# A change to a kernel

A Trainium2 kernel in Tile. Each change is traced through the code before it is run; then its result is given, and at the end why.

## The inputs

From the reference program:

~~~python
D_MODEL = 1024
BATCH = 1
SEQ = 1024
DEPTH = 1
HEAD_DIM = 64
SSM_WIDTH = 3 * D_MODEL // 8
FFT_WIDTH = D_MODEL // 4
ATT_WIDTH = D_MODEL - SSM_WIDTH - FFT_WIDTH
SSM_GROUP = 16
SSM_GROUPS = SSM_WIDTH // SSM_GROUP
SSM_STATE = 64
FFT_HEADS = FFT_WIDTH // HEAD_DIM
N_Q_HEADS = ATT_WIDTH // HEAD_DIM
N_KV_HEADS = 2
GQA_GROUP = N_Q_HEADS // N_KV_HEADS
KV_WIDTH = N_KV_HEADS * HEAD_DIM
IN_WIDTH = SSM_WIDTH + FFT_WIDTH + ATT_WIDTH + 2 * KV_WIDTH
WINDOW = 128
BLOCK = 128
KV_SPAN = 3 * BLOCK
D_FF = ((8 * D_MODEL // 3 + 255) // 256) * 256
DT_MIN = 1e-3
DT_MAX = 1e-1
RMS_EPS = 1e-6
NEG_INF = -1e30
N_BRANCHES = 4
BRANCH_WIDTH = D_MODEL // N_BRANCHES
LRU_CONV = 4
LRU_BLOCKS = 8
LRU_BLOCK = BRANCH_WIDTH // LRU_BLOCKS
LRU_C = 8.0
POOL_WINDOWS = (2, 4, 8, 16)
POOL_GROUP = BRANCH_WIDTH // len(POOL_WINDOWS)
HGRN_HEADS = 4
HGRN_DK = BRANCH_WIDTH // HGRN_HEADS
HGRN_DV = BRANCH_WIDTH // HGRN_HEADS
HGRN_CHUNK = 64
SCONV_WIDTH = 3
D_FF_2 = 4 * D_MODEL
def setup_inputs(seed=0):
    out = dict(first_inputs(seed))
    for name, value in second_inputs(seed + 1).items():
        if name != "x":
            out[name + "_2"] = value
    return out
def setup_inputs(seed=0):
    import zlib
    import numpy as np
    out = dict(_drawn_inputs(seed))
    spreads = {}
    factors = {'lam_re': 200.0,
     'conv_b': 8.0,
     'lru_b_a_2': 64.0,
     'lru_b_x_2': 30.236,
     'hgrn_norm_2': 14.111,
     'lam_im': 64.0,
     'log_dt': 45.984,
     'b_re': 45.0,
     'b_im': 46.184,
     'c_re': 44.528,
     'c_im': 43.184,
     'lru_conv_b_2': 4.29,
     'pool_scale_2': 3.91}
    for name, (base, spread) in spreads.items():
        noise = np.random.default_rng([zlib.crc32(name.encode()), seed]).standard_normal(out[name].shape)
        drawn = base * np.exp(spread * noise) if base else spread * noise
        out[name] = jnp.asarray(drawn.astype(out[name].dtype))
    for name, factor in factors.items():
        out[name] = (out[name] * factor).astype(out[name].dtype)
    return out
~~~

## The kernel

This version passes the check below. Parts that the changes do not touch are left out, as marked.

~~~python
import math
from contextlib import ExitStack
import numpy as np
import concourse.bacc as bacc
import concourse.bass as bass
import concourse.tile as tile
from concourse import mybir
from concourse.bass_utils import run_bass_kernel_spmd
F32 = mybir.dt.float32
F32R = mybir.dt.float32r
I32 = mybir.dt.int32
BF16 = mybir.dt.bfloat16
AF = mybir.ActivationFunctionType
ALU = mybir.AluOpType
PSUM = bass.MemoryType.PSUM
DRAM = bass.MemoryType.DRAM
P = 128
T = 1024
H = 512
KT = 8
EPS = 1e-6
NG = 24
MAGIC = 12582912.0
# ... lines 24 to 31 left out
PC = {}
# ... lines 33 to 42 left out
NPC = _n
class K:
    pass
def drive(*streams):
    live = [[g, float(n), 0.0, None] for g, n in streams]
    while live:
# ... lines 49 to 51 left out
        try:
            c = next(s[0])
        except StopIteration:
            live.remove(s)
            continue
        if callable(c):
            s[3] = c
        else:
            s[2] += c
def finish(gen):
    drive((gen, 1.0))
class Tagged:
    def __init__(self, pool, bufs):
        self.pool, self.bufs = pool, bufs
    def tile(self, shape, dt, tag, name):
        return self.pool.tile(shape, dt, tag=tag, bufs=self.bufs[tag], name=name)
class Cut:
    def __init__(self, t):
        self.t, self.n = t, 0
    def tile(self, shape, dt, tag=None, name=None):
        o, self.n = self.n, self.n + shape[1]
        t = self.t[:, o:o + shape[1]]
        return t if dt == F32 else t.bitcast(dt)
    def next(self, n):
        return lambda: self.tile([P, n], F32)
def rr(ap):
    return ap.bitcast(F32)
class Weights:
    AHEAD = 1
    def __init__(self, k, src, n, first=0):
        self.k, self.src, self.n = k, src, n
        self.loaded = self.pos = first
        self.parts = {}
    def _prep(self, i, room=None):
        nc, pool = self.k.nc, self.k.wp
        r = pool.tile([P, KT, P], F32, tag="raw", bufs=2, name=f"wraw{i}")
        nc.sync.dma_start(out=r, in_=self.src[i])
        if room:
            hi, lo = (room(F32R).rearrange("p (m c) -> p m c", c=P) for _ in range(2))
        else:
            hi = pool.tile([P, KT, P], F32R, tag="whi", bufs=3, name=f"whi{i}")
            lo = pool.tile([P, KT, P], F32R, tag="wlo", bufs=3, name=f"wlo{i}")
        nc.scalar.copy(hi, r)
        nc.vector.tensor_tensor(out=lo, in0=r, in1=rr(hi), op=ALU.subtract)
        self.parts[i] = (hi, lo)
    def next(self, n=1, room=None):
        while self.loaded < min(self.pos + n + self.AHEAD, self.n):
            self._prep(self.loaded, room if self.pos + 2 <= self.loaded < self.pos + n else None)
            self.loaded += 1
        out = [self.parts.pop(self.pos + j) for j in range(n)]
        self.pos += n
        return out if n > 1 else out[0]
def mm3(nc, ps, rhs, halves, first=True, last=True):
    cut = lambda h: h if isinstance(h, slice) else S2H[h]
    n = len(rhs)
    for i, (wh, wl, xh, xl) in enumerate(rhs):
        a, z = first and i == 0, last and i == n - 1
        for h in halves:
            nc.tensor.matmul(ps(h), lhsT=wh, rhs=xh[:, cut(h)], start=a, stop=False)
        for h in halves:
            nc.tensor.matmul(ps(h), lhsT=wh, rhs=xl[:, cut(h)], start=False, stop=False)
        for h in halves:
            nc.tensor.matmul(ps(h), lhsT=wl, rhs=xh[:, cut(h)], start=False, stop=z)
def lin(k, ps, wsub, act, halves=(0, 1)):
    hi, lo = wsub
    mm3(k.nc, ps,
        [(hi[:, i], lo[:, i], act[0][i], act[1][i]) for i in range(KT)], halves)
def new_act(k):
    hi = [k.ap.tile([P, T], F32R, tag=f"ah{i}", name=f"acth{i}") for i in range(KT)]
    lo = [k.ap.tile([P, T], F32R, tag=f"al{i}", name=f"actl{i}") for i in range(KT)]
    return hi, lo
def split(k, hi, lo, x):
    k.nc.scalar.copy(hi, x)
    k.nc.vector.tensor_tensor(out=lo, in0=x, in1=rr(hi), op=ALU.subtract)
def rsqrt(V, r, ms, t):
    M, Ad = ALU.mult, ALU.add
    V.tensor_scalar(out=r.bitcast(I32), in0=ms.bitcast(I32), scalar1=-0.5, scalar2=float(0x5F3759DF), op0=M, op1=Ad)
    for _ in range(3):
        newton(V, r, ms, t)
def newton(V, r, ms, t):
    M, Ad = ALU.mult, ALU.add
    V.scalar_tensor_tensor(out=t, in0=r, scalar=-0.5, in1=r, op0=M, op1=M)
    V.tensor_tensor(out=t, in0=t, in1=ms, op=M)
    V.scalar_tensor_tensor(out=r, in0=t, scalar=1.5, in1=r, op0=Ad, op1=M)
def row_rstd(k, srcs):
    nc, V = k.nc, k.nc.vector
    n = len(srcs)
    st = k.sm.tile([P, 4, 2], F32, tag="st", bufs=4, name="st")
    ss, ms, r, t = (st[:, j, 0:n] for j in range(4))
    for j, s in enumerate(srcs):
        nc.scalar.activation(k.bd["junk"](), s, AF.Square, accum_out=ss[:, j:j + 1])
    nc.scalar.activation(t, ss, AF.Sqrt, scale=1.0 / T, bias=k.eps)
    V.tensor_scalar(out=ms, in0=ss, scalar1=1.0 / T, scalar2=EPS, op0=ALU.mult, op1=ALU.add)
    V.reciprocal(out=r, in_=t)
    newton(V, r, ms, t)
    return r
def post_pair(k, ys, xs, gg, dst):
    nc, V = k.nc, k.nc.vector
    r = row_rstd(k, ys)
    for j, y in enumerate(ys):
        V.scalar_tensor_tensor(out=y, in0=y, scalar=r[:, j:j + 1], in1=gg, op0=ALU.mult, op1=ALU.mult)
        V.tensor_tensor(out=y, in0=y, in1=xs[j], op=ALU.add)
        nc.sync.dma_start(out=dst[j], in_=y)
def scaled_T(k, ys, ps_of):
    nc = k.nc
    r = row_rstd(k, ys)
    dg = []
    for j in range(2):
        dg.append(k.bd["dg"]())
        nc.scalar.mul(dg[j], k.ident, r[:, j:j + 1])
    for q in range(2):
        ps = ps_of()
        for i in range(4):
            kt = 4 * q + i
            for j in range(2):
                nc.tensor.matmul(ps[:, i, j * P:(j + 1) * P], lhsT=ys[j][:, kt * P:(kt + 1) * P], rhs=dg[j], start=True, stop=True)
        for i in range(4):
            yield 4 * q + i, ps[:, i]
def pre_pair(k, ys, pr, A, sh, act):
    nc, V = k.nc, k.nc.vector
    o = slice(pr * 256, pr * 256 + 256)
    for kt, ps in scaled_T(k, ys, lambda: k.pmm.tile([P, 4, 256], F32, tag="pmm", name="ps_tr")):
        hi, lo = act[0][kt][:, o], act[1][kt][:, o]
        a = A[:, kt:kt + 1]
        if sh is None:
            nc.scalar.activation(hi, ps, AF.Copy, scale=a)
            V.scalar_tensor_tensor(out=lo, in0=ps, scalar=a, in1=rr(hi), op0=ALU.mult, op1=ALU.subtract)
        else:
            u = k.bd["u"]()
            nc.scalar.activation(u, ps, AF.Identity, scale=a, bias=sh[:, kt:kt + 1])
            split(k, hi, lo, u)
class Boundary:
    def __init__(self, k, src, dst, gg, A, sh, act):
        self.k, self.src, self.dst, self.gg_row, self.A, self.sh, self.act = k, src, dst, gg, A, sh, act
        self.xs = {}
    def load(self, tt):
        if tt < 8:
            self.xs[tt] = self.k.bd["xl"]()
            self.k.nc.sync.dma_start(out=self.xs[tt], in_=self.src[tt])
    def start(self):
        self.gg = self.k.bd["gg"]()
        self.k.nc.sync.dma_start(out=self.gg, in_=self.gg_row)
        self.load(0)
        self.load(1)
    def row(self, Y, tt):
# ... lines 197 to 199 left out
        elif tt % 2:
            t = (tt - 1, tt)
        else:
            return
        ys = [Y[i] for i in t]
        post_pair(k, ys, [self.xs[i] for i in t], self.gg, [self.dst[i] for i in t])
        for i in t:
            self.load(i + 2)
        if self.act is not None:
            pre_pair(k, ys, tt // 2, self.A, self.sh, self.act)
def rows(k, parts, lhs, tt, ps, start=True, stop=True):
    nc = k.nc
    o = slice(tt * P, (tt + 1) * P)
    n = len(parts)
    for i in range(n):
        a, z = start and i == 0, stop and i == n - 1
        wh, wl = (a_.rearrange("p m c -> p (m c)") for a_ in parts[i])
        xh, xl = (a_[:, o] for a_ in lhs[i])
        for c in range(2):
            nc.tensor.matmul(ps[c], lhsT=xh, rhs=wh[:, S2H[c]], start=a, stop=False)
        for c in range(2):
            nc.tensor.matmul(ps[c], lhsT=xh, rhs=wl[:, S2H[c]], start=False, stop=False)
        for c in range(2):
            nc.tensor.matmul(ps[c], lhsT=xl, rhs=wh[:, S2H[c]], start=False, stop=z)
def rows_sum(k, ps, y, first):
    for c in range(2):
        o = y[:, S2H[c]]
        if first:
            k.nc.scalar.copy(o, ps[c])
        else:
            k.nc.vector.tensor_tensor(out=o, in0=o, in1=ps[c], op=ALU.add)
def row_halves(k):
    return [k.psm.tile([P, H], F32, tag="psm", name="ps_row") for _ in range(2)]
def row_pair(k):
    p = k.pmm.tile([P, T], F32, tag="pmm", name="ps_rows")
    return [p[:, S2H[c]] for c in range(2)]
def rows_group(k, w, lhs, Y, first, bnd=None, n_early=0):
    n = len(lhs)
    parts = w.next(n, k.bd["spare"] if n > 2 else None)
    if bnd is not None:
        bnd.start()
    early = {}
    for tt in range(n_early):
        early[tt] = (row_halves if tt < 2 else row_pair)(k)
        rows(k, parts[:2], lhs[:2], tt, early[tt], stop=False)
    for tt in range(8):
        if tt in early:
            ps = early[tt]
            rows(k, parts[2:], lhs[2:], tt, ps, start=False)
        else:
            ps = row_halves(k)
            rows(k, parts, lhs, tt, ps)
        rows_sum(k, ps, Y[tt], first)
        if bnd is not None:
            bnd.row(Y, tt)
def halves(k, w, act, n=2):
    ws = w.next(n)
    ps = [[k.psm.tile([P, H], F32, tag="psm", name="ps_half") for _ in range(2)] for _ in range(n)]
    for o, h in ((slice(0, 512), 0), (slice(512, 768), 1), (slice(768, 1024), 1)):
        for t in range(n):
            lin(k, lambda _: ps[t][h][:, o.start - h * H:o.stop - h * H], ws[t], act, (o,))
    return ps
def ffn(k, w, n_groups, up, bnd):
    Y = [k.t4.tile([P, T], F32, tag="y4", bufs=KT, name=f"y{m}") for m in range(8)]
    pend = None
    for G in range(n_groups):
        g = [tuple(k.t4.tile([P, T], F32R, tag="g4", bufs=8, name=n) for n in ("ghi", "glo")) for _ in range(2)]
        up(G, g)
        if pend is not None and G < n_groups - 1:
            rows_group(k, w, pend, Y, G == 1)
            pend = None
        pend = (pend or []) + g
    rows_group(k, w, pend, Y, False, bnd, 3)
def ffn1(k, w, act, bnd):
# ... lines 274 to 288 left out
    def up(G, g):
        for j in range(2):
            f = 2 * G + j
            cg, cv = (k.t4.tile([P, T], F32, tag="c4", bufs=4, name=n) for n in ("cg", "cv"))
            if f == 0:
                pg, pv = halves(k, w, act)
            else:
                pg, pv = ([k.pmm.tile([P, T], F32, tag="pmm", name=n)] for n in ("ps_g", "ps_v"))
# ... lines 297 to 304 left out
def ffn2(k, w, act, bnd):
    nc, V = k.nc, k.nc.vector
    def up(G, g):
        first = halves(k, w, act) if G == 0 else None
        for j in range(2):
            r = k.t4.tile([P, T], F32, tag="c4", bufs=4, name="rl")
            if G == 0:
                ps = first[j]
            else:
                ps = [k.pmm.tile([P, T], F32, tag="pmm", name="ps_u")]
# ... lines 315 to 321 left out
def gemv1(k, i, r):
    nc = k.nc
    nc.sync.dma_start(out=r, in_=k.A["wa"][i])
    nc.vector.tensor_tensor_reduce(out=r, in0=r, in1=k.crow, scale=1.0, scalar=0.0, op0=ALU.mult, op1=ALU.add,
                                   accum_out=k.mod[:, i:i + 1])
def mod_rest(k, room):
    V = k.nc.vector
    for i in range(16, 48):
        gemv1(k, i, room(i))
        yield 1.0
    V.tensor_tensor(out=k.mod[:, 16:48], in0=k.mod[:, 16:48], in1=k.pcall("b_ada")[:, 16:48], op=ALU.add)
    V.tensor_tensor(out=k.cols[:, 8:16], in0=modcol(k, 2), in1=k.pcall("g_post_mix"), op=ALU.mult)
    V.scalar_tensor_tensor(out=k.cols[:, 16:24], in0=modcol(k, 4), scalar=1.0, in1=k.pcall("g_pre_ffn"), op0=ALU.add, op1=ALU.mult)
    V.tensor_tensor(out=k.cols[:, 24:32], in0=modcol(k, 5), in1=k.pcall("g_post_ffn"), op=ALU.mult)
    for j, o in ((0, 8), (1, 24)):
        k.nc.sync.dma_start(out=k.rows[j:j + 1].rearrange("a (m p) -> p (a m)", p=P), in_=k.cols[:, o:o + 8])
def modcol(k, i):
    return k.mod[:, 8 * i:8 * i + 8]
def small_exp(k, pool, x, shape, tag, minus_one=False):
    nc, V = k.nc, k.nc.vector
    mk = lambda n: pool.tile(shape, F32, tag=f"{tag}_{n}", name=f"{tag}_{n}")
    n, f, p, e = mk("n"), mk("f"), mk("p"), mk("e")
    ei = pool.tile(shape, I32, tag=f"{tag}_i", name=f"{tag}_i")
# ... lines 345 to 367 left out
NS = 48
def s5_tables(k, sp, tmp):
    nc, V = k.nc, k.nc.vector
    s = sp.tile([P, 3, NS], F32, name="s5s")
    nc.sync.dma_start(out=s, in_=k.A["s5s"].rearrange("p a g d -> p a (g d)"))
    lr, li, ld = s[:, 0], s[:, 1], s[:, 2]
    mk = lambda n, shape=(P, NS): sp.tile(list(shape), F32, name="s5_" + n)
# ... lines 375 to 381 left out
    def reduce(o, n):
        V.tensor_scalar(out=n, in0=o, scalar1=INV2PI, scalar2=MAGIC, op0=M, op1=Ad)
        V.tensor_scalar(out=n, in0=n, scalar1=MAGIC, scalar2=None, op0=Su)
        for c in (C2PI_1, C2PI_2, C2PI_3):
            V.scalar_tensor_tensor(out=o, in0=n, scalar=-c, in1=o, op0=M, op1=Ad)
        V.tensor_scalar(out=o, in0=o, scalar1=3.1415925, scalar2=-3.1415925, op0=ALU.min, op1=ALU.max)
# ... lines 388 to 402 left out
    are, aim = mk("are"), mk("aim")
# ... lines 404 to 408 left out
    u0, u1 = (tmp.tile([P, 8, NS], F32, tag="t2", name=f"s5_u{j}") for j in (0, 1))
    def cmul(ore, oim, a, b, t0, t1):
        tt(t0, a[0], b[0], M)
        tt(t1, a[1], b[1], M)
        tt(ore, t0, t1, Su)
        tt(t0, a[0], b[1], M)
        tt(t1, a[1], b[0], M)
        tt(oim, t0, t1, Ad)
# ... lines 417 to 439 left out
    q = [sp.tile([P, NS, 8], F32, name=f"s5_q{c}") for c in (0, 1)]
# ... lines 441 to 451 left out
    e = [sp.tile([P, NS, 8], F32, name=f"s5_e{c}") for c in (0, 1)]
# ... lines 453 to 455 left out
        pr, pi = (v(pw[:, c], d)[:, :, es] for c in (0, 1))
# ... lines 457 to 460 left out
    return dict(q=q, e=e, r8=r8, w8=w8)
def s5(k, sp, tb, U):
    nc, V = k.nc, k.nc.vector
    M, Ad, Su = ALU.mult, ALU.add, ALU.subtract
    t2 = lambda n: k.t2.tile([P, 512], F32, tag="t2", name="s5" + n)
    ps_ = lambda n, shape=(P, 512): k.ps5.tile(list(shape), F32, tag="psm", name="ps_" + n)
    zs = sp.tile([P, 352], F32, name="c_z")
    nc.sync.dma_start(out=zs, in_=k.A["c_z"])
    jm = sp.tile([P, P], F32, name="c_j")
    nc.sync.dma_start(out=jm, in_=k.A["c_j"])
    kio = sp.tile([P, P], F32, name="c_k")
    nc.sync.dma_start(out=kio, in_=k.A["c_k"])
    def inputs(s, c):
        c.kt = sp.tile([P, 2, 8, 16], F32, tag="kt", bufs=1, name="kt")
        c.cts, c.wvs = [], []
        dd = sp.tile([16, 8, 16], F32, tag="dd", bufs=1, name="dd")
        V.tensor_tensor(out=dd, in0=k.ident[0:16, 0:16].unsqueeze(1).to_broadcast([16, 8, 16]),
                        in1=k.pcall("dskip")[0:16, 8 * s:8 * s + 8].unsqueeze(2).to_broadcast([16, 8, 16]), op=M)
        for b in range(4):
            g0 = 8 * s + 2 * b
            bb = sp.tile([P, 2, 4, 16], F32, tag="bb", bufs=2, name="bb")
            nc.sync.dma_start(out=bb, in_=k.A["s5b"][g0 // 2])
            ct = sp.tile([P, 3, 2, 16], F32, tag="ct", bufs=5, name="ct")
# ... lines 484 to 504 left out
    def within(c):
        c.tm = k.tm([P, 8, 8, 16])
        for hf in range(2):
            tp = ps_("t", (P, 4, P))
            for ii in range(4):
                i = 4 * hf + ii
                for d, off in ((0, 112 + 16 * (7 - i)), (1, 112 - 16 * i)):
                    nc.tensor.matmul(tp[:, ii], lhsT=zs[:, off:off + P], rhs=c.kt[:, d].rearrange("p g c -> p (g c)"),
                                     start=d == 0, stop=d == 1)
            for ii in range(4):
                nc.scalar.copy(c.tm[:, :, 4 * hf + ii], tp[:, ii].rearrange("p (g c) -> p g c", c=16))
            yield 1.0
    def begin(s, c, b, q):
# ... lines 518 to 522 left out
        L3 = sp.tile([P, 4, 192], F32, tag="l3", bufs=2, name="l3")
# ... lines 524 to 548 left out
    def scan(q):
        q.y = t2("y")
        x, y = q.x, q.y
        V.tensor_tensor(out=x, in0=q.cs, in1=q.vp, op=M)
        V.tensor_tensor(out=y, in0=q.sn, in1=q.jp, op=M)
        V.tensor_tensor(out=x, in0=x, in1=y, op=Su)
        for n in range(4):
            o = slice(n * P, (n + 1) * P)
            rv = tb["r8"][:, q.n0 + n:q.n0 + n + 1].to_broadcast([P, P])
            ya, xa = (y[:, o], x[:, o]) if n % 2 == 0 else (y[:, o][:, ::-1], x[:, o][:, ::-1])
            V.tensor_tensor_scan(out=ya, data0=rv, data1=xa, initial=0.0, op0=M, op1=Ad)
        yield 1.0
# ... lines 561 to 594 left out
def fourier(k, fp, y):
    nc, V = k.nc, k.nc.vector
    M, Ad, Su = ALU.mult, ALU.add, ALU.subtract
    ps_ = lambda n, shape=(P, 512): k.pat.tile(list(shape), F32, tag="sc", name="ps_" + n)
# ... lines 599 to 611 left out
    ps = ps_("cw", (P, 2, 2, P))
# ... lines 613 to 630 left out
    AB = [k.scr(0, c).rearrange("p (t e) -> p t e", t=4) for c in range(2)]
# ... lines 632 to 651 left out
        mp = ps_("m", (P, 1))
        for tt in range(4):
            nc.tensor.matmul(mp, lhsT=AB[0][:, tt, t * P:(t + 1) * P], rhs=k.altc, start=tt == 0, stop=False)
        nc.tensor.matmul(mp, lhsT=a5[:, t * P:(t + 1) * P], rhs=alt[:, 0:1], start=False, stop=True)
# ... lines 656 to 661 left out
def attention(k, sp, q, kt, vt):
# ... lines 663 to 667 left out
    nsink = sp.tile([P, 6], F32, name="nsink")
    V.tensor_scalar(out=nsink, in0=sink, scalar1=-1.0, scalar2=None, op0=ALU.mult)
    room = [(5, 0), (5, 1), (6, 0), (6, 1), (0, 0), (0, 1)]
    def begin(n, c):
        c.k0, c.k1 = max(n - 1, 0), min(n + 2, 8)
        c.n, c.nk = n, (c.k1 - c.k0) * P
        sm = sp.tile([P, 4, 6], F32, tag="asm", bufs=3, name="asm")
        c.nm, c.es, c.den, c.rd = (sm[:, j] for j in range(4))
        c.ss = [k.scr(*room[3 * (n % 2) + t])[:, 0:768].rearrange("p (w s) -> p w s", w=2) for t in range(3)]
    def score(c, h):
        t, w = divmod(h, 2)
        n, nk, s = c.n, c.nk, c.ss[t]
        b0 = (c.k0 - n + 1) * P
        o = slice(64 * w, 64 * w + 64)
        ps = k.psm.tile([P, 384], F32, tag="psm", name="ps_s")
        nc.tensor.matmul(ps[:, :nk], lhsT=q[t][o, n * P:(n + 1) * P], rhs=kt[o, c.k0 * P:c.k1 * P], start=True, stop=True)
        V.tensor_tensor_reduce(out=s[:, w, :nk], in0=ps[:, :nk], in1=bias[t][:, w, b0:b0 + nk], scale=1.0,
                               scalar=nsink[:, h:h + 1], op0=ALU.add, op1=ALU.min, accum_out=c.nm[:, h:h + 1])
    def exp(c, h):
        s = c.ss[h // 2][:, h % 2, :c.nk]
        nc.scalar.activation(s, s, AF.Exp, scale=-1.0, bias=c.nm[:, h:h + 1], accum_out=c.den[:, h:h + 1])
        if h == 5:
            V.tensor_tensor(out=c.es, in0=sink, in1=c.nm, op=ALU.add)
            nc.scalar.activation(c.es, c.es, AF.Exp)
    def turn(c, h):
        t, w = divmod(h, 2)
        tp = k.pat.tile([P, 384], F32, tag="sc", name="ps_pt")
        pt = sp.tile([P, 384], F32, tag="pt", bufs=2, name="pt")
        for b in range(c.k1 - c.k0):
            nc.tensor.transpose(tp[:, b * P:(b + 1) * P], c.ss[t][:, w, b * P:(b + 1) * P], k.ident)
        nc.scalar.copy(pt[:, :c.nk], tp[:, :c.nk])
        return pt
    def weigh(c, h, pt):
        nb = c.k1 - c.k0
        w = h % 2
        for b in range(nb):
            nc.tensor.matmul(c.op[:, h], lhsT=pt[:, b * P:(b + 1) * P], rhs=vt[:, c.k0 + b, 64 * w:64 * w + 64], start=b == 0, stop=b == nb - 1)
    def end(c):
        n = c.n
        V.tensor_tensor(out=c.den, in0=c.den, in1=c.es, op=ALU.add)
        V.reciprocal(out=c.rd, in_=c.den)
        os = sp.tile([P, 384], F32, tag="os", bufs=1, name="os")
        V.tensor_tensor(out=os.rearrange("p (h v) -> p h v", h=6), in0=c.op, in1=c.rd.unsqueeze(2).to_broadcast([P, 6, 64]), op=ALU.mult)
        tp = k.pat.tile([P, 3, P], F32, tag="sc", name="ps_ot")
        for t in range(3):
            nc.tensor.transpose(tp[:, t], os[:, t * P:(t + 1) * P], k.ident)
        for t in range(3):
            nc.scalar.copy(q[t][:, n * P:(n + 1) * P], tp[:, t])
# ... lines 716 to 721 left out
    for n in range(8):
# ... lines 723 to 727 left out
        c.op = k.pat.tile([P, 6, 64], F32, tag="o", name="ps_o")
# ... lines 729 to 743 left out
def to_chunks(k, uj, u):
    d = k.dp.tile([8, P, P], F32, tag="uj", bufs=3, name="uj_d")
    k.nc.sync.dma_start(out=d.rearrange("j p k -> p j k"), in_=uj)
    k.nc.sync.dma_start(out=u.rearrange("p g k -> p (g k)"), in_=d.rearrange("j (c g) k -> (j c) (g k)", c=16))
def s5_out(k, U, y):
    nc, V = k.nc, k.nc.vector
    wg = [k.t2.tile([P, 3, P], F32, tag="t2", name="wglu") for _ in range(3)]
    for i in range(3):
        nc.sync.dma_start(out=wg[i], in_=k.A["wglu"][:, i])
    for s in range(3):
        d = k.dp.tile([8, P, P], F32, tag=f"uy{s}", name=f"uy{s}")
        nc.sync.dma_start(out=d.rearrange("j (c g) k -> (j c) (g k)", c=16), in_=U[s].rearrange("p g k -> p (g k)"))
        nc.sync.dma_start(out=U[s], in_=d.rearrange("j p k -> p j k"))
    for m in range(3):
        hi, lo = y(m)
        for h in range(2):
            j = slice(4 * h, 4 * h + 4)
            ps = k.psm.tile([P, 4, P], F32, tag="psm", name="ps_glu")
            for i in range(3):
                nc.tensor.matmul(ps, lhsT=wg[i][:, m], rhs=U[i][:, j], start=i == 0, stop=i == 2)
            sg, o = (k.t2.tile([P, 4, P], F32, tag="t2", name=n) for n in ("sg", "so"))
# ... lines 765 to 768 left out
def start(k, w, act, xp, room):
    nc, V = k.nc, k.nc.vector
    k.bd = dict(junk=lambda: xp.tile([P, T], BF16, name="junk"))
    xs = []
    for tt in range(8):
        x = xp.tile([P, T], F32, name=f"x{tt}")
        nc.sync.dma_start(out=x, in_=k.A["x"][tt])
        xs.append(x)
    nc.sync.dma_start(out=k.crow, in_=k.A["cb"])
    ws = w.next(2)
    for pr in range(4):
        r = row_rstd(k, xs[2 * pr:2 * pr + 2])
        for j in range(2):
            x = xs[2 * pr + j]
            V.tensor_scalar(out=x, in0=x, scalar1=r[:, j:j + 1], scalar2=None, op0=ALU.mult)
    ps = [k.pmm.tile([P, T], F32, tag="pmm", name="ps_z") for _ in range(2)]
    A = k.cols[:, 0:8]
    for kt in range(KT):
        for i in (kt, 8 + kt):
            gemv1(k, i, room())
            V.tensor_tensor(out=k.mod[:, i:i + 1], in0=k.mod[:, i:i + 1], in1=k.pc("b_ada", i), op=ALU.add)
        V.scalar_tensor_tensor(out=A[:, kt:kt + 1], in0=k.mod[:, 8 + kt:9 + kt], scalar=1.0, in1=k.pc("g_pre_mix", kt),
                               op0=ALU.add, op1=ALU.mult)
        for h in range(2):
            pt = k.psm.tile([P, 4, P], F32, tag="psm", name="ps_x")
            for j in range(4):
                nc.tensor.transpose(pt[:, j], xs[4 * h + j][:, kt * P:(kt + 1) * P], k.ident)
            u = xp.tile([P, H], F32, tag="u", bufs=4, name="u")
            nc.scalar.activation(u, pt.rearrange("p a b -> p (a b)"), AF.Identity, scale=A[:, kt:kt + 1], bias=k.mod[:, kt:kt + 1])
            split(k, act[0][kt][:, S2H[h]], act[1][kt][:, S2H[h]], u)
        for t in range(2):
            mm3(nc, lambda h: ps[t][:, S2H[h]], [(ws[t][0][:, kt], ws[t][1][:, kt], act[0][kt], act[1][kt])], (0, 1),
                first=kt == 0, last=kt == KT - 1)
    return ps
def block1_mixer(k, w, boundary):
    nc, tc = k.nc, k.tc
    def tp(n, c, bufs=1, **kw):
        return c.enter_context(tc.tile_pool(name=n, bufs=bufs, reuse_waits="tile", **kw))
    with ExitStack() as c0:
        k.psm = k.ps5 = tp("psm", c0, 4, space=PSUM)
        c_mm, c_left, c_u = ExitStack(), ExitStack(), ExitStack()
        k.pmm = tp("pmm", c_mm, 2, space=PSUM)
        act = new_act(k)
        spa = tp("s5a", c_left)
        k.crow = spa.tile([P, T], F32, name="crow")
        c_wa = ExitStack()
        wa = tp("wa", c_wa)
        room = lambda: wa.tile([P, T], F32, tag="wa", bufs=4, name="wa")
        with ExitStack() as c1:
            first = start(k, w, act, tp("stx", c1), room)
        k.t4 = Tagged(tp("t4", c0, side="right"), dict(t4=8))
        up = tp("s5u", c_u, side="right")
        k.t2 = tp("t2", c_u, 14, side="right")
        U = [up.tile([P, KT, P], F32, name=f"U{s}") for s in range(3)]
        z = []
        def w_in(i):
            if i < 2:
                ps = first[i]
            else:
                ps = k.pmm.tile([P, T], F32, tag="pmm", name="ps_z")
                lin(k, lambda h: ps[:, S2H[h]], w.next(), act)
            t = k.t4.tile([P, T], F32, tag="t4", name=f"z{i}")
            if i < 3:
# ... lines 832 to 834 left out
            elif 5 <= i < 8:
                nc.scalar.mul(t, ps, -0.125)
            else:
                nc.scalar.copy(t, ps)
            z.append(t)
        for i in range(3):
            w_in(i)
        k.tm = lambda s: spa.tile(s, F32, tag="tm", bufs=1, name="tm")
# ... lines 843 to 846 left out
        def y(i):
            if i not in names:
                names[i] = tuple(k.ap.tile([P, T], F32R, tag=t % i, name="act") for t in ("ah%d", "al%d"))
            return names[i]
        def main():
# ... lines 852 to 854 left out
            vt = k.t4.tile([P, KT, P], F32, tag="t4", name="vt")
            for hf in range(2):
                ps = k.pmm.tile([P, 4, P], F32, tag="pmm", name="ps_vt")
                for b in range(4):
                    nc.tensor.transpose(ps[:, b], z[9][:, (4 * hf + b) * P:(4 * hf + b + 1) * P], k.ident)
                nc.scalar.copy(vt[:, 4 * hf:4 * hf + 4], ps)
            c_mm.close()
            k.pat = Tagged(tp("pat", c_mm, space=PSUM), dict(sc=3, o=1))
            k.scr = lambda i, j: k.ap.tile([P, T], F32, tag=("ah%d", "al%d")[j] % i, name="scr")
            yield from fourier(k, z[3:5], y)
            ready.append(1)
            yield from attention(k, sp, z[5:8], z[8], vt)
            c_mm.close()
            k.pmm = tp("pmm_b", c_mm, 2, space=PSUM)
            for t in range(2):
                split(k, *y(5 + t), z[5 + t])
            Y.extend(k.t4.tile([P, T], F32, tag="t4", name=f"y{tt}") for tt in range(8))
            for n in range(2):
                parts, lhs = w.next(2), [y(i) for i in W_OUT_ORDER[2 * n:2 * n + 2]]
                for tt in range(8):
                    ps = row_pair(k)
# ... lines 876 to 878 left out
        def rest():
            yield lambda: ready
            yield from mod_rest(k, lambda i: k.scr(*((7, 0), (7, 1), (1, 1), (1, 0))[i % 2]))
        Y, ready = [], []
        drive((main(), 200.0), (s5(k, sp, tb, U), 160.0), (rest(), 50.0))
        c_left.close()
        out = tp("s5y", c0)
        for i in (7, 0, 1, 2):
            names[i] = tuple(out.tile([P, T], F32R, name=f"s5y{i}{n}") for n in "hl")
        split(k, *y(7), z[7])
        s5_out(k, U, y)
        c_u.close()
        rows_group(k, w, [y(i) for i in W_OUT_ORDER[4:]], Y, False, boundary(tp("bnd", c0)))
        c_mm.close()
def block_diag(k, j):
    t = k.mp.tile([P, 2, P], F32, tag="bd", bufs=2, name=f"bd{j}")
    k.nc.sync.dma_start(out=t, in_=k.A["bd"][:, j])
    return t
def short_conv(k, z):
# ... lines 898 to 900 left out
    for i in range(2):
        t = k.t4.tile([P, T], F32, tag="bt", name="sc_c")
# ... lines 903 to 908 left out
    for i in range(2):
        y = k.t4.tile([P, T], F32, tag="ys", name="sc_y")
# ... lines 911 to 917 left out
def pooling(k, z):
# ... lines 919 to 921 left out
    pinv = k.mp.tile([P, 2, 16], F32, name="pinv")
    nc.sync.dma_start(out=pinv, in_=k.A["c_pinv"])
    out, ds = [], []
    def last():
        for x, d, i in zip(out, ds, (0, 1)):
            for h in (0, 1):
                ps = k.psm.tile([P, H], F32, tag="psm", name="ps_pl")
                nc.tensor.matmul(ps, lhsT=wb[:, i], rhs=d[:, S2H[h]], start=True, stop=True)
                nc.scalar.activation(x[:, S2H[h]], ps, AF.Copy, scale=k.pc("psc", i))
    for i in range(2):
        x = k.t4.tile([P, T], F32, tag="ys", name="pl_x")
        nc.scalar.copy(x, z())
        bufs = [k.t4.tile([P, T], F32, tag="bt", name="pl_s") for _ in range(2)]
# ... lines 935 to 949 left out
def lru_tables(k):
    nc, V = k.nc, k.nc.vector
    M, Ad = ALU.mult, ALU.add
    mp = Cut(k.mp.tile([P, 20], F32, name="lt"))
    mk = lambda n: mp.tile([P, 2], F32)
# ... lines 955 to 971 left out
def lru(k, z, sp4):
# ... lines 973 to 976 left out
    for i in range(2):
        ps = z()
        xc = k.t4.tile([P, T], F32, tag="ys", name="lru_xc")
        nc.scalar.activation(xc, ps, AF.Identity, scale=k.pc("lcw3", i), bias=k.pc("lcb", i))
# ... lines 981 to 984 left out
    for i in range(2):
        t = k.t4.tile([P, T], F32, tag="ys", name="lru_gl")
# ... lines 987 to 989 left out
    for i in range(2):
        xc, g = out[i], []
        for w, b in ((wa, "lba"), (wx, "lbx")):
            t = k.t4.tile([P, T], F32, tag="bt", name="lru_g")
            for h in (0, 1):
                pg = k.psm.tile([P, H], F32, tag="psm", name="ps_lru")
# ... lines 996 to 1001 left out
        w = k.t4.tile([P, T], F32, tag="bt", name="lru_w")
# ... lines 1003 to 1013 left out
def hgrn_bounds(k):
    nc, V = k.nc, k.nc.vector
    mp = Cut(k.mp.tile([P, 10], F32, name="hb"))
    mk = lambda n: mp.tile([P, 2], F32)
# ... lines 1018 to 1028 left out
def hgrn_qk(k, z, first):
# ... lines 1030 to 1032 left out
    mk = lambda n, tag="m4": k.t4.tile([P, T], F32, tag=tag, name="h_" + n)
# ... lines 1034 to 1053 left out
def hgrn_vg(k, z, vt, g):
    nc, V = k.nc, k.nc.vector
    mk = lambda n, tag: k.t4.tile([P, T], F32, tag=tag, name="h_" + n)
    for i in range(2):
        t, v = mk("i", "bt"), k.t4.tile([P, KT, P], F32, tag="m4", name="h_vt")
        nc.scalar.copy(t, z())
        for hf in range(2):
            ps = k.psm.tile([P, 4, P], F32, tag="psm", name="ps_hv")
# ... lines 1062 to 1067 left out
        ps = z()
# ... lines 1069 to 1073 left out
def hgrn(k, q, kk, b, vt, g):
    nc, V = k.nc, k.nc.vector
    M, Ad, Su = ALU.mult, ALU.add, ALU.subtract
    mask = k.mp.tile([P, 7, 64], F32, name="hmask")
    nc.sync.dma_start(out=mask, in_=k.A["c_mask"])
    mi = mask.bitcast(I32)
    t2 = lambda n: k.t2.tile([P, H], F32, tag="t2", name="h" + n)
    sb = [k.mp.tile([P, 2, 64], F32, name=f"hst{j}") for j in range(2)]
# ... lines 1082 to 1084 left out
    qb = [k.t2.tile([P, 4, 2, 64], F32, tag="qb", name="h_qb") for _ in range(2)]
# ... lines 1086 to 1088 left out
    for i in range(2):
        for hf in range(2):
            o = S2H[hf]
            qs, ks, bs = q[i][:, o], kk[i][:, o], b[i][:, o]
            ST = k.t2.tile([P, 2, 4, P], F32, tag="st4", name="h_st")
            for e in range(2):
                r = slice(64 * e, 64 * e + 64)
                ps = k.psm.tile([P, 4, P], F32, tag="psm", name="ps_hd")
# ... lines 1097 to 1101 left out
            for l in range(7):
                w = 64 >> l
                E = t2("E")
# ... lines 1105 to 1117 left out
                ps = k.psm.tile([P, 4, 2, 64], F32, tag="psm", name="ps_hl")
# ... lines 1119 to 1129 left out
            dk = k.mp.tile([P, 4], F32, tag="hdk", bufs=2, name="hdk")
# ... lines 1131 to 1134 left out
            ps = k.psm.tile([P, 4, P], F32, tag="psm", name="ps_hk")
# ... lines 1136 to 1142 left out
            po = k.psm.tile([P, 4, 2, 64], F32, tag="psm", name="ps_ho")
            for c in range(4):
# ... lines 1145 to 1150 left out
                if n < 7:
                    pst = k.psm.tile([P, 2, 64], F32, tag="psm", name="ps_hs")
# ... lines 1153 to 1164 left out
            sm = k.mp.tile([P, 3, 8], F32, tag="hsm", bufs=2, name="hsm")
# ... lines 1166 to 1173 left out
            ps = k.psm.tile([P, 4, P], F32, tag="psm", name="ps_ht")
# ... lines 1175 to 1178 left out
def mixer2(k, w, act, boundary):
    nc, V, tc = k.nc, k.nc.vector, k.tc
    c0 = ExitStack()
    tp = lambda n, c=c0, bufs=1, **kw: c.enter_context(tc.tile_pool(name=n, bufs=bufs, reuse_waits="tile", **kw))
    k.pmm = tp("pmm2", bufs=2, space=PSUM)
    k.psm = tp("psm2", bufs=4, space=PSUM)
    k.t4 = Tagged(tp("m2t4"), dict(m4=8, ys=6, bt=3, sg=4))
    k.mp = tp("m2s")
    def z():
        ps = k.pmm.tile([P, T], F32, tag="pmm", name="ps_z2")
        lin(k, lambda h: ps[:, S2H[h]], w.next(), act)
        return ps
    def gate():
        sg = k.t4.tile([P, T], F32, tag="sg", name="sgate")
        nc.scalar.activation(sg, z(), AF.Sigmoid)
        return sg
    def gates():
        out = []
        for _ in range(4):
            out.append(gate())
            yield 10.4
        return out
    def parts(tag, x):
        hi, lo = (k.t4.tile([P, T], F32R, tag=tag, name=n) for n in ("phi", "plo"))
        split(k, hi, lo, x)
        return hi, lo
    ys, merged = {}, [None] * KT
    def weigh(br, q, sgs, y):
        wh, wl = w.next()
        for j in range(4):
            m, sg = 4 * q + j, sgs[j]
            if merged[m] is None:
                merged[m] = dst = k.t4.tile([P, T], F32, tag="m4", name=f"merged{m}")
            else:
                dst = sg
            for h in (0, 1):
                ps = k.psm.tile([P, H], F32, tag="psm", name="ps_bo")
# ... lines 1216 to 1220 left out
    with ExitStack() as ch:
        k.t2 = Tagged(tp("m2h", ch), dict(t2=5, st4=1, qb=2))
        qkb = hgrn_qk(k, z, first)
        vt, ys[2] = [], []
        sp4 = lru_tables(k)
        got = {}
        def main():
            yield from hgrn_vg(k, z, vt, ys[2])
            ys[3] = yield from short_conv(k, z)
            ys[1], last = yield from pooling(k, z)
            sgs = []
            for j in range(4):
                sgs.append(gate())
                yield 10.4
                if j == 1:
                    last()
            got["sgs"] = sgs
        drive((main(), 167.0), (hgrn(k, *qkb, vt, ys[2]), 50.0))
    k.by = tp("m2y")
    def branch(br, sgs=None):
        y = []
        for i in range(2):
            hi, lo = (k.by.tile([P, T], F32R, tag="by", bufs=4, name=n) for n in ("byh", "byl"))
            split(k, hi, lo, ys[br][i])
            y.append((hi, lo))
        for q in range(2):
            if sgs is None:
                sgs = yield from gates()
            weigh(br, q, sgs, y)
            yield 10.4
            sgs = None
    def lru_():
        ys[0] = yield from lru(k, z, sp4)
    finish(branch(3, got["sgs"]))
    l = lru_()
    for _ in range(4):
        next(l)
    drive((branch(1), 104.0), (l, 2.0))
    finish(branch(0))
    c = branch(2)
    for _ in range(5):
        next(c)
    lhs = [parts("bt" if m == 3 else "ys", merged[m]) for m in range(4)]
    finish(c)
    for m in range(4, KT):
        if m < 6:
            hi, lo = (k.by.tile([P, T], F32R, tag="by", bufs=4, name=n) for n in ("phi", "plo"))
            split(k, hi, lo, merged[m])
            lhs.append((hi, lo))
        else:
            lhs.append(parts("sg", merged[m]))
    Y = [k.t4.tile([P, T], F32, tag="m4", name=f"y{tt}") for tt in range(8)]
    tile_ = lambda tag, n, dt=F32: k.t4.tile([P, T], dt, tag=tag, name=n)
    k.bd = dict(junk=lambda: k.mp.tile([P, T], BF16, name="junk"), dg=Cut(tile_("bt", "dg")).next(P), xl=lambda: tile_("ys", "xl"), gg=lambda: tile_("bt", "gg"),
                spare=lambda dt: tile_("ys", "spare", dt))
    rows_group(k, w, lhs[0:2], Y, True)
    rows_group(k, w, lhs[2:4], Y, False)
    rows_group(k, w, lhs[4:], Y, False, boundary())
    c0.close()
def ffn_order(n_groups, ups, down):
    out = []
    for G in range(n_groups):
        for f in (2 * G, 2 * G + 1):
            out += [("col",) + u(f) for u in ups]
        if G:
            out += [("row", down, 2 * G - 2), ("row", down, 2 * G - 1)]
    return out + [("row", down, 2 * n_groups - 2), ("row", down, 2 * n_groups - 1)]
BRANCHES = [3, 1, 0, 2]
W_OUT_ORDER = [3, 4, 5, 6, 7, 0, 1, 2]
# ... lines 1290 to 1293 left out
    slots = {0: [4, 3, 5, 6, 8, 9, 7, 2], 1: [0, 1]}
# ... lines 1295 to 1302 left out
N_SUB = len(weight_order())
def pack_weights(d):
    out = np.empty((N_SUB, P, KT, P), np.float32)
    for n, (kind, a, b) in enumerate(weight_order()):
        if kind == "col":
            out[n] = d[a][:, b * P:(b + 1) * P].reshape(KT, P, P).transpose(1, 0, 2)
        elif kind == "row":
            out[n] = d[a][b * P:(b + 1) * P].reshape(P, KT, P)
        else:
            w = d["w_branch_2"][a][:, b * H:(b + 1) * H]
            out[n] = w.reshape(2, P, 4, P).transpose(1, 2, 0, 3).reshape(P, KT, P)
    return out
def cols(v):
    v = np.asarray(v, np.float32).reshape(-1)
    return v.reshape(-1, P).T
Q_HEADS = [0, 3, 1, 4, 2, 5]
U_COLS = np.arange(384).reshape(3, 8, 16).transpose(0, 2, 1).reshape(-1)
def pack(i):
# ... lines 1321 to 1335 left out
    def put(name, v):
        o, n = PC[name]
        pc[:, o:o + n] = v
# ... lines 1339 to 1350 left out
    put("hnorm", np.tile(f["hgrn_norm_2"][0], 2)[:, None])
    put("sink", np.broadcast_to(f["sink"][0][Q_HEADS], (P, 6)))
    put("dskip", np.tile(f["d_skip"][0].reshape(NG, 16).T, (8, 1)))
    a["pcol"] = pc
    def dup(v):
        return np.tile(v[0].transpose(2, 1, 0), (2, 1, 1))
# ... lines 1357 to 1361 left out
    cr, ci = (np.tile(f[n][0].transpose(2, 0, 1), (2, 1, 1)) for n in ("c_re", "c_im"))
    a["s5c"] = np.stack([cr, ci], 1).reshape(P, 2, 12, 2, 16).transpose(2, 0, 1, 3, 4)
    a["wglu"] = f["w_glu"][0][U_COLS][:, U_COLS].reshape(3, P, 3, P).transpose(1, 0, 2, 3)
    def blocks(v, n):
        m = P // n
        out = np.zeros((P, v.shape[0] // m, P), np.float32)
        for j in range(v.shape[0]):
            o = (j % m) * n
            out[o:o + n, j // m, o:o + n] = v[j]
        return out
    a["bd"] = np.stack([blocks(f["w_fft"][0], 64), blocks(f["pool_w_2"][0], 64),
                        blocks(f["lru_w_a_2"][0], 32), blocks(f["lru_w_x_2"][0], 32)], 1)
    a.update(constants())
# ... lines 1375 to 1416 left out
def setup(ctx, tc, A):
# ... lines 1418 to 1420 left out
    tp = lambda n, **kw: ctx.enter_context(tc.tile_pool(name=n, bufs=1, **kw))
    cp, k.sm = tp("const"), tp("small")
    k.wp, k.ap, k.dp = tp("wp"), tp("actp"), tp("dram", space=DRAM)
    pcol = cp.tile([P, NPC], F32, name="pcol")
    nc.sync.dma_start(out=pcol, in_=A["pcol"])
    k.pcall = lambda n: pcol[:, PC[n][0]:PC[n][0] + PC[n][1]]
    k.pc = lambda n, i: pcol[:, PC[n][0] + i:PC[n][0] + i + 1]
    k.ident = cp.tile([P, P], F32, name="ident")
    nc.sync.dma_start(out=k.ident, in_=A["c_id"])
    ccol = cp.tile([P, 4], F32, name="ccol")
    nc.sync.dma_start(out=ccol, in_=A["c_col"])
    k.sgn, k.altc, k.pwin = ccol[:, 0:1], ccol[:, 1:2], ccol[:, 2:4]
    k.hpi = cp.tile([P, 1], F32, name="hpi")
    nc.vector.memset(k.hpi, math.pi / 2)
    k.eps = cp.tile([P, 1], F32, name="eps")
    nc.vector.memset(k.eps, EPS)
    k.one = cp.tile([P, 1], F32, name="one")
    nc.vector.memset(k.one, 1.0)
    k.mod = cp.tile([P, 48], F32, name="mod")
    k.cols = cp.tile([P, 32], F32, name="cols")
    return k
def ffn_phase(k, fn, w, act, boundary):
    with ExitStack() as c:
        tp = lambda n, bufs=1, **kw: c.enter_context(k.tc.tile_pool(name=n, bufs=bufs, reuse_waits="tile", **kw))
        k.pmm = tp("pmmf", bufs=2, space=PSUM)
        k.psm = tp("psmf", bufs=4, space=PSUM)
        k.t4 = tp("f4")
        bp = tp("fb")
        k.bd = bound_tiles(bp)
        k.bd["spare"] = lambda dt: k.t4.tile([P, T], dt, tag="c4", bufs=4, name="spare")
        fn(k, w, act, boundary)
def bound_tiles(p, xl=3):
    return dict(junk=lambda: p.tile([P, T], BF16, name="junk"),
                dg=lambda: p.tile([P, P], F32, tag="dg", bufs=4, name="dg"),
                xl=lambda: p.tile([P, T], F32, tag="xl", bufs=xl, name="xl"),
                gg=lambda: p.tile([P, T], F32, name="gg"),
                u=lambda: p.tile([P, 256], F32, tag="u", bufs=2, name="u"),
                spare=lambda dt: p.tile([P, T], dt, tag="spare", bufs=4, name="spare"))
class Later:
    def __init__(self, k, *a, last=False):
        self.k, self.a, self.last, self.act = k, a, last, None
    def start(self):
        self.act = None if self.last else new_act(self.k)
        self.b = Boundary(self.k, *self.a, self.act)
        self.b.start()
    def row(self, Y, tt):
        self.b.row(Y, tt)
def build(tc, A, out):
    with ExitStack() as ctx:
        k = setup(ctx, tc, A)
        w = Weights(k, A["W"], N_SUB)
        x = [A["x"]] + [k.dp.tile([8, P, T], F32, name=f"xr{j}") for j in range(3)] + [out]
        k.rows = k.dp.tile([2, T], F32, name="rows")
        row = lambda j: k.rows[j:j + 1].to_broadcast([P, T])
        b = [Later(k, x[0], x[1], row(0), k.cols[:, 16:24], modcol(k, 3)),
             Later(k, x[1], x[2], row(1), k.pcall("n_mix_pre"), None),
             Later(k, x[2], x[3], A["gr"][0], k.pcall("n_mlp_pre"), None),
             Later(k, x[3], x[4], A["gr"][1], None, None, last=True)]
        def first(pool):
            k.bd = bound_tiles(pool, 2)
            return b[0]
        block1_mixer(k, w, first)
        ffn_phase(k, ffn1, w, b[0].act, b[1])
        mixer2(k, w, b[1].act, lambda: b[2])
        ffn_phase(k, ffn2, w, b[2].act, b[3])
def kernel(**inputs):
    arrays = pack(inputs)
    nc = bacc.Bacc("TRN2", target_bir_lowering=False, num_devices=1)
    A = {n: nc.dram_tensor("in_" + n, a.shape, F32, kind="ExternalInput").ap() for n, a in arrays.items()}
    out = nc.dram_tensor("out", (8, P, T), F32, kind="ExternalOutput").ap()
    with tile.TileContext(nc) as tc:
        build(tc, A, out)
    r = run_bass_kernel_spmd(nc, [{"in_" + n: a for n, a in arrays.items()}], core_ids=[0])
    return np.ascontiguousarray(r.results[0]["out"].reshape(1, T, KT * P))
~~~

## The check

Each version is built for the chip and then run in the instruction-level simulator with its race detector on. The run must end, and the outputs must be finite and agree with the reference within bounds. A version can fail by a data race, a semaphore race, a deadlock, NaN or inf, wrong values, a read of memory that it has not written, or a refusal by the build. The simulator fills memory that was never written with NaN and refuses most reads of bytes that still belong to an earlier tile. Tile gives a tile its slot at its first write; tiles of one tag take their slots in the order in which the code first writes them, while other ready work may be reordered; a deadlock over slots is found when the kernel is built.

## Change 1, to the kernel above

~~~diff
--- before.py
+++ after.py
@@ -152,25 +152,34 @@
         V.scalar_tensor_tensor(out=y, in0=y, scalar=r[:, j:j + 1], in1=gg, op0=ALU.mult, op1=ALU.mult)
         V.tensor_tensor(out=y, in0=y, in1=xs[j], op=ALU.add)
         nc.sync.dma_start(out=dst[j], in_=y)
-def scaled_T(k, ys, ps_of):
+def scaled_T(k, ys, pr, ps_of):
     nc = k.nc
     r = row_rstd(k, ys)
-    dg = []
+    late = pr >= k.bd["late"]
+    sc = []
     for j in range(2):
-        dg.append(k.bd["dg"]())
-        nc.scalar.mul(dg[j], k.ident, r[:, j:j + 1])
+        if late:
+            sc.append(k.bd["dg"]())
+            nc.scalar.mul(sc[j], k.ident, r[:, j:j + 1])
+        else:
+            sc.append(k.bd["z"]())
+            nc.scalar.mul(sc[j], ys[j], r[:, j:j + 1])
     for q in range(2):
         ps = ps_of()
         for i in range(4):
             kt = 4 * q + i
             for j in range(2):
-                nc.tensor.matmul(ps[:, i, j * P:(j + 1) * P], lhsT=ys[j][:, kt * P:(kt + 1) * P], rhs=dg[j], start=True, stop=True)
+                o = ps[:, i, j * P:(j + 1) * P]
+                if late:
+                    nc.tensor.matmul(o, lhsT=ys[j][:, kt * P:(kt + 1) * P], rhs=sc[j], start=True, stop=True)
+                else:
+                    nc.tensor.transpose(o, sc[j][:, kt * P:(kt + 1) * P], k.ident)
         for i in range(4):
             yield 4 * q + i, ps[:, i]
 def pre_pair(k, ys, pr, A, sh, act):
     nc, V = k.nc, k.nc.vector
     o = slice(pr * 256, pr * 256 + 256)
-    for kt, ps in scaled_T(k, ys, lambda: k.pmm.tile([P, 4, 256], F32, tag="pmm", name="ps_tr")):
+    for kt, ps in scaled_T(k, ys, pr, lambda: k.pmm.tile([P, 4, 256], F32, tag="pmm", name="ps_tr")):
         hi, lo = act[0][kt][:, o], act[1][kt][:, o]
         a = A[:, kt:kt + 1]
         if sh is None:
@@ -1271,7 +1280,7 @@
             lhs.append(parts("sg", merged[m]))
     Y = [k.t4.tile([P, T], F32, tag="m4", name=f"y{tt}") for tt in range(8)]
     tile_ = lambda tag, n, dt=F32: k.t4.tile([P, T], dt, tag=tag, name=n)
-    k.bd = dict(junk=lambda: k.mp.tile([P, T], BF16, name="junk"), dg=Cut(tile_("bt", "dg")).next(P), xl=lambda: tile_("ys", "xl"), gg=lambda: tile_("bt", "gg"),
+    k.bd = dict(junk=lambda: k.mp.tile([P, T], BF16, name="junk"), late=2, z=lambda: tile_("bt", "z"), dg=Cut(tile_("bt", "dg")).next(P), xl=lambda: tile_("ys", "xl"), gg=lambda: tile_("bt", "gg"),
                 spare=lambda dt: tile_("ys", "spare", dt))
     rows_group(k, w, lhs[0:2], Y, True)
     rows_group(k, w, lhs[2:4], Y, False)
@@ -1449,8 +1458,9 @@
         k.bd = bound_tiles(bp)
         k.bd["spare"] = lambda dt: k.t4.tile([P, T], dt, tag="c4", bufs=4, name="spare")
         fn(k, w, act, boundary)
-def bound_tiles(p, xl=3):
+def bound_tiles(p, xl=3, z=2, late=2):
     return dict(junk=lambda: p.tile([P, T], BF16, name="junk"),
+                late=late, z=lambda: p.tile([P, T], F32, tag="z", bufs=z, name="z"),
                 dg=lambda: p.tile([P, P], F32, tag="dg", bufs=4, name="dg"),
                 xl=lambda: p.tile([P, T], F32, tag="xl", bufs=xl, name="xl"),
                 gg=lambda: p.tile([P, T], F32, name="gg"),
@@ -1477,7 +1487,7 @@
              Later(k, x[2], x[3], A["gr"][0], k.pcall("n_mlp_pre"), None),
              Later(k, x[3], x[4], A["gr"][1], None, None, last=True)]
         def first(pool):
-            k.bd = bound_tiles(pool, 2)
+            k.bd = bound_tiles(pool, 2, 1, 1)
             return b[0]
         block1_mixer(k, w, first)
         ffn_phase(k, ffn1, w, b[0].act, b[1])
~~~

### Trace

1. Diff, in order.
   - `scaled_T` gains `pr`. For `pr >= k.bd["late"]` it keeps the diagonal form (`dg`, [128,128] fp32). Otherwise it writes two scaled rows `k.bd["z"]()`, [128,1024] fp32, and turns them with `nc.tensor.transpose(o, sc[j][...], k.ident)` into the same PSUM regions.
   - `pre_pair` passes `pr`.
   - mixer2's `k.bd` gains `late=2` and `z` on tag `bt` (3 bufs).
   - `bound_tiles` gains `z=2, late=2` and a tag `z` with `bufs=z`, 4 KiB per slot.
   - `first` calls `bound_tiles(pool, 2, 1, 1)`: xl=2, z=1, late=1.

2. Names. `scaled_T` is called from `pre_pair` only in the printed code, and its three live users are block1's end, ffn1's end and mixer2's end. Each of their dictionaries holds `late`, `z` and `dg`. `start` sets a `k.bd` with `junk` alone, but it calls only `row_rstd`. The last boundary has `act` None, so `if self.act is not None` skips `pre_pair`. No missing key appears.

3. Operands. `nc.scalar.mul(sc[j], ys[j], r[:, j:j + 1])` is ScalarE from SBUF to SBUF with a [P,1] scale. The transpose takes fp32 data, an fp32 128x128 identity and an fp32 PSUM output of 128 columns, the form `start` already uses. Each `ps` is 4x256 fp32 = 4 KiB, two banks: i=0,1 in the first and i=2,3 in the second. Each 128-column piece lies inside one bank.

4. Values. The old product gives ys[j]^T times diag(r), that is, row t of ys scaled by r[t], then transposed. The new form scales row t by r[t] on ScalarE and transposes it. Both put partition = feature and column = token. Could the flags of several transposes in one bank harm each other? Nothing accumulates here. The Trainium skill's PSUM page says four transposes packed in a bank, all with the first flag, are fine because nothing accumulates. Values agree.

5. mixer2's `bt` tag, 3 slots. The two `bt` parts of lhs[3] are read by `rows_group(k, w, lhs[2:4], ...)`, which precedes the boundary group. Then `gg` is written by DMA and stays live to the last `post_pair`. Pair 0 writes z0 and z1 into the other two slots; they are free after the second rows_group. Pair 1's z2 and z3 follow when z0 and z1 are released.
   `dg` is created early in the dict but first written in pair 2, so it holds no slot before then. It takes the slot of z2 or z3. At most gg + z + z, or gg + dg, are live. Does the Cut overrun? Pairs 2 and 3 take 4 x 128 = 512 of 1024 columns. The tag's order of first writes closes this place without a cycle.

6. ffn1's end: z=2, late=2. Pair 0 takes both `z` slots. Pair 1's first z waits for the 8 transposes that read pair 0's first z, and these depend only on pair 0's two `mul`s and on `pmm` slots. The `pmm` slots are freed by `pre_pair`'s evacuations. Pairs 2 and 3 use `dg`, 4 bufs. `z` adds 8 KiB per partition; pool totals cannot be formed, since parts of ffn1 and the constants are left out.

7. block1's end: z=1, late=1. For pr=0, `late` is `0 >= 1` = False, so the z branch runs twice:
   - j=0: `sc.append(k.bd["z"]())`, then `nc.scalar.mul(sc[0], ys[0], ...)` takes the only slot of tag `z`.
   - j=1: a second tile of tag `z`, and `nc.scalar.mul(sc[1], ys[1], ...)` needs a slot at this first write.
   
   The slot is freed only after every accessor of sc[0]: transposes (q,i,0) for q=0,1 and i=0..3, eight reads at kt=0..7. All are written in the code after sc[1]'s mul.

8. Could those eight reads be scheduled ahead while sc[1]'s mul waits? Their data is ready: ys[0], r, ident. The two `ps_tr` tiles (q=0 and q=1) fit in `pmm_b`'s 2 buffers, so the slot count alone does not forbid it; readiness must be checked through the bank.
   Code order in the first bank of q=0 is (i=0,j=0), (i=0,j=1), (i=1,j=0), (i=1,j=1). All four write the same 2 KiB bank of one PSUM tile from TensorE. Tile tracks PSUM dependencies by bank, and two TensorE instructions on one bank keep queue order. So (0,0,0) may go, then (0,0,1) must go before (0,1,0).

9. Follow it. (0,0,1) reads sc[1], so it waits for the second mul. The second mul waits for the slot of sc[0]. That release waits for (0,1,0), a reader of sc[0] at columns 128..255. (0,1,0) is queued behind (0,0,1) in the same bank. This is a cycle of four: mul(sc[1]) -> release(sc[0]) -> (0,1,0) -> (0,0,1) -> mul(sc[1]). The second bank (i=2,3) and q=1 repeat it. No DMA or other engine can break it, since the only `z` slot belongs to sc[0].

10. Does the passing form share this? There the two diagonals used `dg` with bufs=4, so both were live together. The single `z` buffer is new. For pr=1..3 in block1, `late` is True and `dg` serves, but pair 0 comes first.

11. The remaining new access is the ACT `mul` over [P,T], which reads Y rows after `post_pair`'s add and beside the output DMA, which also reads. Two readers need no order, and Tile orders the add before both. No race is seen.

12. Weighing. Values, keys, operand rules, mixer2's `bt` and ffn1's `z=2` hold. The decisive place is block1's pair 0: two tiles of tag `z` needed at once, one slot, and reads interleaved inside a PSUM bank. The cycle should be found when the kernel is built. The doubt is whether the scheduler truly keeps same-bank TensorE writes in code order; if it did not, the eight j=0 reads could run first with two `pmm` slots. A space refusal is a lesser possibility. The forecast is a deadlock over the `z` slot.

Verdict before the run: it deadlocks (chance of passing: 14 in 100).

### Result

The version deadlocked.

~~~text
DeadlockException: Deadlock detected!
Tile z_3639 (needed by I-3640, InstActivation from kernel.py::166) is waiting for a slot of tag 'z' (without tag= or offset=, a tile's tag is its name) of pool 'bnd' (bufs=1); all of that tag's slots are held by z_3637.
Tile ps_tr_3783 (needed by I-3784, InstMatmult from kernel.py::174) is waiting for a slot of tag 'pmm' of pool 'pmm_b' (bufs=2); all of that tag's slots are held by ps_tr_3641, ps_tr_3666.
Tile whi21_4330 (needed by I-4332, InstTensorCopy from kernel.py::94) is waiting for a slot of tag 'whi' of pool 'wp' (bufs=3); all of that tag's slots are held by whi18_3523, whi19_4146, whi20_4152.
Tile dg_4059 (needed by I-4060, InstActivation from kernel.py::163) is waiting for a slot of tag 'dg' (without tag= or offset=, a tile's tag is its name) of pool 'bnd' (bufs=4); all of that tag's slots are held by dg_3779, dg_3781, dg_3921, dg_3923.
Tile wraw23_4454 (needed by I-4455, InstDMACopy from kernel.py::88) is waiting for a slot of tag 'raw' of pool 'wp' (bufs=2); all of that tag's slots are held by wraw21_4328, wraw22_4382.
If the tiles on a line above must be live at the same time, raise bufs= for their tag or give some of them another tag.
  line 1501, in kernel: with tile.TileContext(nc) as tc:
~~~

## Trying a fix

Steps 7 to 9 found this. z_3639 is sc[1], wanted by `nc.scalar.mul` at I-3640; z_3637 is sc[0], holding pool `bnd`'s only slot. `bound_tiles(pool, 2, 1, 1)` set that count. Pair 0 needs two slots; the other listed waits fit work queued behind it.

~~~diff
--- before.py
+++ after.py
@@ -1488,5 +1488,5 @@
              Later(k, x[3], x[4], A["gr"][1], None, None, last=True)]
         def first(pool):
-            k.bd = bound_tiles(pool, 2, 1, 1)
+            k.bd = bound_tiles(pool, 2, 2, 1)
             return b[0]
         block1_mixer(k, w, first)
~~~

With two slots both rows of pair 0 live together, and no later pair of block1 uses `z`. The price is 4 KiB per partition. The printed tiles then come to 32 + 64 + 32 + 32 + 42 = 202 KiB plus small constants, against the roughly 208 KiB usable in the Trainium skill's SBUF page. Left-out tiles remain the risk. Chance of passing: 80 in 100.

The patched version passed the check.

The run confirms that two `z` slots break the cycle and that everything fits, ffn1's 8 KiB too; it was not on a chip. The patch cures the fault for the check, adds no order, and gives up 4 KiB per partition in block1 but no part of the change. Correction to "pool `bnd`'s only slot": the only slot of tag `z`; `bnd` also holds `dg` with `bufs=4`. The other `z` sites allow two tiles.

## Why change 1 failed

The message itself gives the rule: tiles of one tag that must be live at the same time need that many buffers, or some of them need another tag. The `j` loop is innermost, so each bank's transposes alternate between the two rows and neither row is finished early. Before the change, `dg` with `bufs=4` kept both diagonals of a pair live. The bank order as the blocking edge is likely, since the message names no transpose.

On a chip. The build stops while the instructions are being ordered, so no program exists and nothing reaches a chip.

The trace in hindsight. Steps 7 to 9 decided it, and they hold. Step 8's remark that two `pmm` buffers do not block q=1 is borne out: both `ps_tr` tiles named there hold slots. Step 12's doubt, whether all eight reads of the first row could run ahead, is settled: they did not all run. Step 5 undercounts: `dg` may take z2's slot while z3 is still live, so `gg`, `dg` and one `z` can be live together, which still fits three slots. Step 6 left space open; the patched version builds with two `z` slots in block1 and in ffn1.

To carry over. When a change writes several tiles of one tag before the reads of the first are done, count how many must be live together and compare with `bufs` at every call site, here a call passing 1. Check also whether the reads interleave the tiles within one PSUM bank, since same-bank order can keep the first tile from being released.
